# A change to a kernel

A Trainium2 kernel in Tile. Each change is traced through the code before it is run; then its result is given, and at the end why.

## The inputs

From the reference program:

~~~python
D_MODEL = 1024
BATCH = 1
SEQ = 256
DEPTH = 2
GRID_W = 64
CTX_LEN = 256
LN_EPS = 1e-5
HEAD_DIM = 64
N_HEADS_A = D_MODEL // (2 * HEAD_DIM)
V_DIM = 2 * HEAD_DIM
QK_W = N_HEADS_A * 2 * HEAD_DIM
V_W = N_HEADS_A * V_DIM
ATTN_OUT = V_W
ATTN_SCALE = HEAD_DIM ** -0.5
Q_BLOCK = 128
ROPE_BASE = 10000.0
ROPE_AXIS_PAIRS = HEAD_DIM // 4
CHUNK = 128
SGU_GROUPS = 4
SGU_W = D_MODEL // 2
SGU_GC = SGU_W // SGU_GROUPS
AB_IN = 2 * QK_W + V_W + 2 * SGU_W
AB_OUT = ATTN_OUT + SGU_W
AB_SPLITS = [QK_W, 2 * QK_W, 2 * QK_W + V_W, 2 * QK_W + V_W + SGU_W]
POOL_WINDOWS = (2, 4, 8, 16)
N_POOL_GROUPS = len(POOL_WINDOWS)
POOL_W = D_MODEL
POOL_GC = POOL_W // N_POOL_GROUPS
P_HEADS = 8
N_KEYS = 128
N_EXPERTS = N_KEYS * N_KEYS
P_TOPK = 16
D_KEY = 256
D_KEY_HALF = D_KEY // 2
PEER_BLOCK = 128
N_MIXERS = 2
N_MOBA = (DEPTH + 1) // 2
N_GDN = DEPTH // 2
MOBA_HEAD_DIM = 128
MOBA_HEADS = D_MODEL // MOBA_HEAD_DIM
MOBA_WIDTH = MOBA_HEADS * MOBA_HEAD_DIM
MOBA_BLOCK = 256
def setup_inputs(seed=0):
    out = dict(first_inputs(seed))
    for name, value in second_inputs(seed + 1).items():
        if name != "x":
            out[name + "_2"] = value
    return out
def setup_inputs(seed=0):
    import zlib
    import numpy as np
    out = dict(_drawn_inputs(seed))
    spreads = {}
    factors = {'ada_b': 2.736,
     'diff_lam': 5.426,
     'diff_norm_g': 7.489,
     'sgu_ln_g': 8.0,
     'sgu_ln_b': 29.767,
     'sgu_b': 7.094,
     'pool_scale': 4.979,
     'ln_g_2': 11.692,
     'ln_b_2': 12.06,
     'gdn_norm_w_2': 49.764}
    for name, (base, spread) in spreads.items():
        noise = np.random.default_rng([zlib.crc32(name.encode()), seed]).standard_normal(out[name].shape)
        drawn = base * np.exp(spread * noise) if base else spread * noise
        out[name] = __import__('jax').numpy.asarray(drawn.astype(out[name].dtype))
    for name, factor in factors.items():
        out[name] = (out[name] * factor).astype(out[name].dtype)
    return out
~~~

## The kernel

This version passes the check below. Parts that the changes do not touch are left out, as marked.

~~~python
import math
from contextlib import ExitStack
import numpy as np
import concourse.bass as bass
import concourse.tile as tile
from concourse import mybir
from concourse._compat import with_exitstack
from concourse.masks import make_identity
F32 = mybir.dt.float32
F32R = mybir.dt.float32r
I32 = mybir.dt.int32
U32 = mybir.dt.uint32
AF = mybir.ActivationFunctionType
ALU = mybir.AluOpType
AX = mybir.AxisListType
PSUM = bass.MemoryType.PSUM
P = 128
T = 256
NT = 2
D = 1024
KC = 8
ALPHA = 4.0 ** 0.25
LN_EPS = 1e-5
RMS_EPS = 1e-6
L2_EPS = 1e-6
LAM_INIT = 0.8 - 0.6 * math.exp(-0.3 * 0)
NE = 128
TOPK = 16
NPRE = 128
PRE_DVE = 1.6
G_STEP = 0.5
RAW = 4
WARM = (24, 16, 6)
WB = 3
class Net:
    def __init__(self, ctx, tc, a):
        self.ctx, self.tc, self.nc, self.a = ctx, tc, tc.nc, a
        ep = ctx.enter_context
        self.const = ep(tc.tile_pool(name="const", bufs=1))
        self.state = ep(tc.tile_pool(name="state", bufs=1))
        self.stream = ep(tc.tile_pool(name="stream", bufs=1))
        self.small = ep(tc.tile_pool(name="small", bufs=2))
        self.ps = ep(tc.tile_pool(name="ps", bufs=4, space=PSUM))
        self.uid = 0
        nc = self.nc
        self.ident = self.const.tile([P, P], F32, name="ident")
        make_identity(nc, self.ident)
        self.cols = self.const.tile([P, a["cols"].shape[1]], F32, name="cols")
        nc.scalar.dma_start(self.cols, a["cols"])
        self.mhalf = self.const.tile([P, 8], F32, name="mhalf")
        nc.vector.memset(self.mhalf, -0.5)
        self.dram = ep(tc.tile_pool(name="dram", bufs=1, space=bass.MemoryType.DRAM))
# ... lines 53 to 56 left out
        self.held = 0
    def nm(self, s):
        self.uid += 1
        return f"{s}{self.uid}"
    def col(self, key, i=0, n=None):
        o, w = COLS[key]
        n = w if n is None else n
        return self.cols[:, o + i:o + i + n]
    def acc(self):
        return self.ps.tile([P, 512], F32, tag="acc", name=self.nm("acc"))
    def mm(self):
        return self.ps.tile([P, 512], F32, tag="mm", name=self.nm("mm"))
    def raw(self, src, n=1024):
        r = self.stream.tile([P, 1024], F32, tag="raw", name=self.nm("raw"), bufs=RAW)
        self.nc.sync.dma_start(r[:, :n], src)
        return r
    def split_w(self, raw):
        nc = self.nc
        w1 = self.stream.tile([P, 1024], F32R, tag="w1", name=self.nm("w1"), bufs=WB)
        w2 = self.stream.tile([P, 1024], F32R, tag="w2", name=self.nm("w2"), bufs=WB)
        nc.scalar.activation(w1, raw, AF.Copy)
        nc.vector.tensor_tensor(w2, raw, w1.bitcast(F32), op=ALU.subtract)
        return w1, w2
    def weights(self, src):
        if self.pre is not None:
            w, self.pre = self.pre, None
            return w
        if self.held:
            self.held -= 1
            with self.tc.issue_after(self.tail[0]), self.tc.issue_after(self.tail[1]):
                return self.split_w(self.raw(src))
        return self.split_w(self.raw(src))
    def ahead(self, s):
        a = self.a
        src = {1: lambda: a["peer_wq"][0, 0], 2: lambda: a["pool_w_in"][0, 0], 3: lambda: a["peer_wq"][1, 0],
               4: lambda: a["moba_vz"][0, 0], 5: lambda: a["gdn_qkv"][8]}
        if s in src and s <= self.end:
            self.pre = self.split_w(self.raw(src[s]()))
    def split_a(self, pool, src, n, tag, x1=None, x2=None):
        nc = self.nc
        if x1 is None:
            x1 = pool.tile([P, n], F32R, tag=tag + "1", name=self.nm(tag))
            x2 = pool.tile([P, n], F32R, tag=tag + "2", name=self.nm(tag))
        for o in range(0, n, 512):
            s = slice(o, min(o + 512, n))
            nc.scalar.activation(x1[:, s], src[:, s], AF.Copy)
            nc.vector.tensor_tensor(x2[:, s], src[:, s], x1[:, s].bitcast(F32), op=ALU.subtract)
        return x1, x2
    def mm3(self, ps, l, r, start, stop):
        mm = self.nc.tensor.matmul
        mm(ps, l[0], r[0], start=start, stop=False)
        mm(ps, l[0], r[1], start=False, stop=False)
        mm(ps, l[1], r[0], start=False, stop=stop)
    def lin_steps(self, src, nkb, acts, pss):
        nw = self.weights(src[0])
        for kb in range(nkb):
            w, nw = nw, self.weights(src[kb + 1]) if kb + 1 < nkb else None
            for (h, t), ps in zip(acts, pss):
                for k in range(2):
                    kc = kb * 2 + k
                    self.mm3(ps, [x[:, kc, t * P:(t + 1) * P] for x in h], [x[:, k * 512:(k + 1) * 512] for x in w],
                             kc == 0, kc == nkb * 2 - 1)
            yield
    def out_steps(self, s, src, h, order=(0, 1, 2, 3), bank=None):
        pcs = self.pieces(bank or self.acc)
        n = len(order)
        seq = [(nb, i) for lo in range(2) for nb in range(2) for i in (range(n - 2 - nb) if lo == 0 else range(n - 2 - nb, n))]
        ws = {}
        def split(x):
            if x < len(seq):
                nb, i = seq[x]
                ws[x] = self.weights(src[nb, order[i]])
        def product(x, t, nb, c, ps):
            i = seq[x][1]
            w = ws[x]
            for k in range(2):
                kc = order[i] * 2 + k
                self.mm3(ps, [z[:, kc, t * P:(t + 1) * P] for z in h],
                         [z[:, k * 512 + c.start:k * 512 + c.stop] for z in w], i == 0 and k == 0, i == n - 1 and k == 1)
        split(0)
        self.mix_begin()
        for x in range(len(seq) - 2):
            split(x + 1)
            if x == len(seq) - 3:
                split(x + 2)
            for pc in pcs:
                if pc[1] == seq[x][0]:
                    product(x, *pc)
                    if seq[x] == (0, n - 1):
                        self.mix(*pc)
            yield
        x = len(seq) - 2
        self.ahead(s + 1)
        for pc in pcs:
            if pc[1] == 1:
                for y in (x, x + 1):
                    product(y, *pc)
                self.mix(*pc)
        yield
    def out_linear(self, *args):
        for _ in self.out_steps(*args):
            pass
    def lin_nat(self, src, nkb, acts, bank=None):
        pss = [(bank or self.acc)() for _ in acts]
        for _ in self.lin_steps(src, nkb, acts, pss):
            pass
        return pss
    def lin_tr(self, src, h, w=None):
        w = w or self.weights(src)
        ps = self.mm()
        for kc in range(KC):
            self.mm3(ps[:, :T], [x[:, kc * P:(kc + 1) * P] for x in w], [x[:, kc, :] for x in h], kc == 0, kc == KC - 1)
        return ps[:, :T]
    def ada_rows(self, g, late=None):
        nc = self.nc
        ps = self.acc()
        for kc in range(KC):
            if late is not None and kc == KC - 1:
                late()
            for hf in range(2):
                r = self.raw(self.a["ada"][g, kc, hf])
                for jj in range(2):
                    j = hf * 2 + jj
# ... lines 180 to 184 left out
        nc.vector.tensor_tensor(rows, ps, rows, op=ALU.add)
        pt = self.mm()
        for b in range(4):
            nc.tensor.transpose(pt[:, b * P:(b + 1) * P], rows[:, b * P:(b + 1) * P], self.ident)
        nr = 2 if g == 0 else 1
        c = self.const.tile([P, nr, 2, KC], F32, name=self.nm("adac"))
        for r in range(nr):
# ... lines 192 to 195 left out
        if g > 0:
            d = self.dram.tile([4, 512], F32, name=self.nm("adar"))
# ... lines 198 to 202 left out
    def silu_c(self, r):
        nc = self.nc
        x = self.raw(self.a["c_rows"][r:r + 1].to_broadcast([P, D]))
        cb = [self.mm() for _ in range(2)]
        for i in range(2):
            nc.scalar.activation(cb[i], x[:, i * 512:(i + 1) * 512], AF.Silu)
        return cb
    def ada_cols(self, i, cb):
        nc = self.nc
        c = self.const.tile([P, KC], F32, name=self.nm("adac"))
        part = self.small.tile([P, 2, KC], F32, tag="adap", name=self.nm("adap"))
        for k in range(KC):
# ... lines 215 to 218 left out
            if k == KC - 1:
# ... lines 220 to 222 left out
                if i % 3 == 2:
                    d = self.dram.tile([KC, P], F32, name=self.nm("adag"))
# ... lines 225 to 227 left out
    def load_gate(self, s):
        d = self.gates[s]
        self.gate = self.stream.tile([P, D], F32, tag="raw", name=self.nm("gate"), bufs=RAW)
        k = d.shape[0]
        self.nc.sync.dma_start(self.gate.rearrange("p (k c) -> p k c", k=k), d[None].to_broadcast([P, k, D // k]))
    def vec(self, i, r=0):
        return self.vecs[i, r]
    def affine(self, s):
        nc = self.nc
        ab = self.small.tile([P, 2, KC], F32, tag="ab", name=self.nm("ab"))
        g, b = self.col("ln_g", (s - 1) * KC, KC), self.col("ln_b", (s - 1) * KC, KC)
        nc.vector.scalar_tensor_tensor(ab[:, 0], self.vec(3 * s + 1), 1.0, g, op0=ALU.add, op1=ALU.mult)
        nc.vector.scalar_tensor_tensor(ab[:, 1], self.vec(3 * s + 1), 1.0, b, op0=ALU.add, op1=ALU.mult)
        nc.vector.tensor_tensor(ab[:, 1], ab[:, 1], self.vec(3 * s), op=ALU.add)
        return ab
    def rstd(self, var, n, scale, eps):
        nc = self.nc
        v = self.small.tile([P, n], F32, tag=f"rv{n}", name=self.nm("rv"), bufs=3)
        nc.vector.tensor_scalar(v, var, scale, eps, op0=ALU.mult, op1=ALU.add)
        r = self.small.tile([P, n], F32, tag=f"rs{n}", name=self.nm("rs"), bufs=3)
        nc.gpsimd.tensor_tensor(r, v, self.mhalf[:, :n], op=ALU.pow)
        return r
    def new_h(self):
        h1 = self.state.tile([P, KC, T], F32R, tag="h1", name=self.nm("h1"))
        h2 = self.state.tile([P, KC, T], F32R, tag="h2", name=self.nm("h2"))
        return h1, h2
    def pieces(self, bank, halves=True):
        cs = {(0, 0): [(0, 512)], (0, 1): [(0, 512)], (1, 0): [(0, 512)], (1, 1): [(0, 256), (256, 512)] if halves else [(0, 512)]}
        return [(t, nb, slice(*c), (bank if c[0] == 0 else self.mm)()[:, :c[1] - c[0]]) for (t, nb), l in cs.items() for c in l]
    def mix_begin(self):
        self.stat = [(self.small.tile([P, 4, 6], F32, tag="bn", name=self.nm("bn")), []) for _ in range(NT)]
        self.mom = [None, None]
    def mix(self, t, nb, c, y):
        nc = self.nc
        z, (st, n) = self.xs[t], self.stat[t]
        f = slice(nb * 512 + c.start, nb * 512 + c.stop)
        nc.vector.tensor_tensor(y, y, self.gate[:, f], op=ALU.mult)
        nc.vector.scalar_tensor_tensor(z[:, f], z[:, f], ALPHA, y, op0=ALU.mult, op1=ALU.add)
        nc.vector.bn_stats(st[:, len(n)], z[:, f])
        n.append(f)
        if t == 1 and self.mom[0] is not None:
            self.mix_end(0)
        if f.stop == D:
            mv = self.small.tile([P, 2], F32, tag="mv", name=self.nm("mv"))
            nc.vector.bn_aggr(mv, st[:, :len(n)])
            self.mom[t] = mv, self.rstd(mv[:, 1:2], 1, 1.0, LN_EPS)
            if t == 1:
                self.mix_end(1)
    def mix_end(self, t):
# ... lines 277 to 280 left out
        nmr = self.small.tile([P, 1], F32, tag="nmr", name=self.nm("nmr"))
# ... lines 282 to 289 left out
        k = (832, 704)[t]
        c = slice(k, D)
        nc.scalar.activation(z[:, c], z[:, c], AF.Identity, bias=nmr, scale=r)
        nc.gpsimd.tensor_tensor(z[:, c], z[:, c], g[:, c], op=ALU.mult)
        nc.gpsimd.tensor_tensor(z[:, c], z[:, c], b[:, c], op=ALU.add)
        c = slice(0, k)
        nc.vector.scalar_tensor_tensor(z[:, c], z[:, c], mv[:, 0:1], g[:, c], op0=ALU.subtract, op1=ALU.mult)
        nc.vector.scalar_tensor_tensor(z[:, c], z[:, c], r, b[:, c], op0=ALU.mult, op1=ALU.add)
        nc.sync.dma_start(self.a["out"][t], z)
    def keep_warm(self, ps, n):
        for _ in range(n):
            self.tc.keep_in_program_order(self.nc.tensor.matmul(ps, self.ident, self.ident, start=True, stop=True))
    def restart(self, s, pool, h=None):
        nc = self.nc
        self.held = 2 if self.pre is not None else 0
        ab = self.affine(s)
        h = h or self.new_h()
        hf = pool.tile([P, KC * T], F32, tag="b0", name=self.nm("hf")).rearrange("p (k t) -> p k t", k=KC)
        gb = pool.tile([P, 2 * D], F32, tag="b1", name=self.nm("lngb")).rearrange("p (x d) -> p x d", x=2)
        nc.sync.dma_start(gb, self.a["ln_rows"][s - 1:s].to_broadcast([P, 2, D]))
        pts = [self.mm().rearrange("p (k t c) -> p k t c", k=2, t=NT) for _ in range(KC // 2)]
        self.keep_warm(pts[0][:, 0, 0], WARM[s % 2])
        for t in range(NT):
            for q, pt in enumerate(pts):
                for k in range(2):
                    kc = q * 2 + k
                    nc.tensor.transpose(pt[:, k, t], self.xs[t][:, kc * P:(kc + 1) * P], self.ident)
        self.keep_warm(self.acc()[:, :P], WARM[2])
        for q, pt in enumerate(pts):
            kc = q * 2
            i0 = nc.scalar.activation(hf[:, kc], pt[:, 0].rearrange("p t c -> p (t c)"), AF.Identity,
                                 bias=ab[:, 1, kc:kc + 1], scale=ab[:, 0, kc:kc + 1])
            i1 = nc.vector.tensor_scalar(hf[:, kc + 1], pt[:, 1].rearrange("p t c -> p (t c)"),
                                    ab[:, 0, kc + 1:kc + 2], ab[:, 1, kc + 1:kc + 2], op0=ALU.mult, op1=ALU.add)
            for k in ((kc, kc + 1), (kc + 1, kc + 2)) if q == 0 else ((kc, kc + 2),):
                k = slice(*k)
                self.split_a(None, *(z[:, k].rearrange("p k t -> p (k t)") for z in (hf,)), (k.stop - k.start) * T, "",
                             *(z[:, k].rearrange("p k t -> p (k t)") for z in h))
        self.tail = i0.ins, i1.ins
        for t in range(NT):
            x = self.xs[t]
            nc.gpsimd.tensor_tensor(x, x, gb[:, 0], op=ALU.mult)
            nc.gpsimd.tensor_tensor(x, x, gb[:, 1], op=ALU.add)
        return h, hf
    def start(self, pool):
        nc, a = self.nc, self.a
        self.cc = pool.tile([P, KC, 32], F32, name="cc")
        nc.vector.memset(self.cc, 0.0)
        nc.scalar.activation(self.cc[:, :, 0:2], self.col("cvec").rearrange("p (k r) -> p k r", r=2), AF.Silu)
        xin = pool.tile([P, 4, D], F32, tag="V", name="xin")
        self.srcs = [xin[:, 2 * i:2 * i + 2].rearrange("p a (k t) -> p (a k) t", t=T) for i in range(2)]
        self.xs = [self.state.tile([P, D], F32, tag=f"xs{t}", name=self.nm("xs")) for t in range(NT)]
        for _ in self.ada_rows(0, lambda: self.load_in(0, "xT")):
            pass
        h = self.new_h()
        self.modulated_in(0, h)
        return h
    def load_in(self, r, n):
        x = self.srcs[r]
        for o in (0, KC // 2):
            self.nc.sync.dma_start(x[:, o:o + KC // 2], self.a[n][:, o:o + KC // 2])
    def modulated_in(self, r, h):
        sc = self.small.tile([P, KC], F32, tag="sc0", name=self.nm("sc0"))
        self.nc.vector.tensor_scalar(sc, self.vec(1, r), 1.0, None, op0=ALU.add)
        x = self.srcs[r]
        self.modulated(x, x, sc, self.vec(0, r), h)
    def modulated(self, src, f, sc, sh, h):
        nc = self.nc
        for q in range(KC // 2):
            k = 2 * q
            nc.scalar.activation(f[:, k], src[:, k], AF.Identity, bias=sh[:, k:k + 1], scale=sc[:, k:k + 1])
            k = 2 * q + 1
            nc.vector.tensor_scalar(f[:, k], src[:, k], sc[:, k:k + 1], sh[:, k:k + 1], op0=ALU.mult, op1=ALU.add)
            self.split_a(None, *(z[:, 2 * q:2 * q + 2].rearrange("p k t -> p (k t)") if z is not None else None
                                 for z in (f,)), 512, "",
                         *(z[:, 2 * q:2 * q + 2].rearrange("p k t -> p (k t)") for z in h))
    def mixer_ab(self, h, pool, bd):
# ... lines 367 to 369 left out
        hc = tuple(bd.tile([P, KC, T], F32R, name=f"c{i}") for i in range(2))
        ca = [(hc, t) for t in range(NT)]
        rope = pool.tile([P, NT, 2, 64], F32, name="rope")
        nc.sync.dma_start(rope, a["rope"])
        sgu_b = self.col("sgu_b")
        lam4 = pool.tile([P, 4, 64], F32, name="lam4")
        sgu_w = pool.tile([P, 4, P], F32, name="sgu_w")
        sgu_ln = pool.tile([P, 2, 512], F32, name="sgu_ln")
        qT = pool.tile([P, 2, 8, T], F32, name="qT")
        nc.gpsimd.memset(qT[64:128, 0], 0.0)
        nc.gpsimd.memset(qT[0:64, 1], 0.0)
        kT = pool.tile([P, 8, 2 * T], F32, name="kT")
        V = pool.tile([P, 4, D], F32, tag="V", name="V")
        def g4(n):
            return pool.tile([P, D], F32, tag="g4", name=self.nm(n), bufs=6)
        def roped(ps, t, o):
            x = ps.rearrange("p (g u f) -> p g u f", g=8, u=2)
            m = pool.tile([P, 512], F32, tag="rm", name=self.nm("rm"), bufs=2)
            o4, m4 = (z.rearrange("p (g u f) -> p g u f", g=8, u=2) for z in (o, m))
            cs, sn = (rope[:, t, i].rearrange("p (u f) -> p u f", u=2) for i in range(2))
            nc.vector.tensor_tensor(o4, x, cs[:, None].to_broadcast([P, 8, 2, 32]), op=ALU.mult)
            for u in range(2):
                nc.vector.tensor_tensor(m4[:, :, u], x[:, :, 1 - u], sn[:, None, u].to_broadcast([P, 8, 32]), op=ALU.mult)
            nc.gpsimd.tensor_tensor(o, o, m, op=ALU.add)
        def half(x, nb):
            return x[:, nb * 512:nb * 512 + 512]
        qn = [g4("qn") for _ in range(NT)]
        kn = [g4("kn") for _ in range(4)]
        for nb in range(2):
# ... lines 399 to 403 left out
        for t in range(NT):
            nc.sync.dma_start(self.xs[t], a["x"][t])
        nc.sync.dma_start(lam4, a["diff_lam"].to_broadcast([P, 4, 64]))
        nc.sync.dma_start(sgu_w, a["sgu_w"])
        nc.sync.dma_start(sgu_ln, a["sgu_ln"].to_broadcast([P, 2, 512]))
        for nb in range(2):
            for i, ps in enumerate(self.lin_nat(w[2 + nb], 4, xa + ca, self.mm)):
                if i >= 2:
                    nc.scalar.copy(half(kn[i - 2], nb), ps)
                else:
                    roped(ps, i, half(kn[2 + i], nb))
            for i, ps in enumerate(self.lin_nat(w[4 + nb], 4, ca + xa)):
                nc.scalar.copy(V[:, i, nb * 512:nb * 512 + 512], ps)
        def turn_q(nb, t):
            pt = self.mm()
            for j in range(4):
                nc.tensor.transpose(pt[:, j * P:(j + 1) * P], qn[t][:, (4 * nb + j) * P:(4 * nb + j + 1) * P], self.ident)
            for m in range(2):
                r = slice(64 * m, 64 * m + 64)
                nc.scalar.mul(qT[r, m, nb * 4:nb * 4 + 4, t * P:(t + 1) * P], pt.rearrange("p (j t) -> p j t", j=4)[r], 0.125)
        def turn_k(nb, i):
            pt = self.mm()
            for j in range(4):
                nc.tensor.transpose(pt[:, j * P:(j + 1) * P], kn[i][:, (4 * nb + j) * P:(4 * nb + j + 1) * P], self.ident)
            nc.vector.tensor_copy(kT[:, nb * 4:nb * 4 + 4, i * P:(i + 1) * P], pt.rearrange("p (j t) -> p j t", j=4))
        for nb in range(2):
# ... lines 430 to 433 left out
        u = [pool.tile([P, 512], F32, name=f"sgu_u{t}") for t in range(NT)]
        cat = pool.tile([P, 2, 12, T], F32R, name="cat")
        gv = []
        pu, pv = self.lin_nat(w[6], 4, xa), self.lin_nat(w[7], 4, xa)
        for t in range(NT):
            nc.scalar.activation(u[t], pu[t], AF.Gelu_apprx_tanh)
            v = pool.tile([P, 512], F32, tag="rm", name=f"sgu_v{t}", bufs=2)
            nc.scalar.activation(v, pv[t], AF.Gelu_apprx_tanh)
            gv.append(v)
        for t, v in enumerate(gv):
            st = self.small.tile([P, 6], F32, tag="bn1", name=self.nm("bn"))
            nc.vector.bn_stats(st, v)
            mv = self.small.tile([P, 2], F32, tag="mv", name=self.nm("mv"))
# ... lines 447 to 451 left out
        def spatial(t):
            v = gv[t]
            ps = self.acc()
            for g in range(4):
                c = slice(g * P, (g + 1) * P)
                nc.tensor.matmul(ps[:, c], sgu_w[:, g], v[:, c], start=True, stop=True)
            for g in range(4):
                c = slice(g * P, (g + 1) * P)
                nc.vector.scalar_tensor_tensor(u[t][:, c], ps[:, c], sgu_b[:, g:g + 1], u[t][:, c], op0=ALU.add, op1=ALU.mult)
        def to_cat(src, c, scale):
            pt = self.acc()
            for k in range(2):
                for t in range(NT):
                    nc.tensor.transpose(pt[:, k * T + t * P:k * T + (t + 1) * P], src(t, k), self.ident)
            cf = pool.tile([P, 512], F32, tag="rm", name=self.nm("cf"), bufs=2)
            if scale is None:
                nc.scalar.copy(cf, pt)
            else:
                nc.scalar.activation(cf, pt, AF.Identity, scale=scale)
            self.split_a(None, cf, 512, "", *(cat[:, i, c:c + 2].rearrange("p k t -> p (k t)") for i in range(2)))
        lp = pool.tile([P, 2, 64], F32, name="lp")
        nc.vector.tensor_tensor(lp, lam4[:, 0::2], lam4[:, 1::2], op=ALU.mult)
        ls = pool.tile([P, 2], F32, name="ls")
        nc.vector.tensor_reduce(ls, lp, axis=AX.X, op=ALU.add)
        nc.scalar.activation(ls, ls, AF.Exp)
        nlam = pool.tile([P, 1], F32, name="nlam")
        nc.vector.scalar_tensor_tensor(nlam, ls[:, 1:2], -LAM_INIT, ls[:, 0:1], op0=ALU.add, op1=ALU.subtract)
        ng = pool.tile([P, 1], F32, name="ng")
        nc.vector.tensor_scalar(ng, self.col("diff_norm_g"), 1.0 - LAM_INIT, None, op0=ALU.mult)
        o_sb = [g4("o_sb").rearrange("p (h e) -> p h e", h=8) for t in range(NT)]
        def probs(hd, t):
            pr = g4("pr").rearrange("p (m k) -> p m k", m=2)
            z = self.small.tile([P, 2], F32, tag="az", name=self.nm("az"), bufs=3)
            nm = self.small.tile([P, 2], F32, tag="amx", name=self.nm("amx"), bufs=3)
# ... lines 486 to 490 left out
            rz = self.small.tile([P, 2], F32, tag="arz", name=self.nm("arz"), bufs=4)
            f = self.small.tile([P, 1], F32, tag="af", name=self.nm("af"), bufs=3)
# ... lines 493 to 496 left out
        def turned(hd, t, pr, rz):
            pt = self.acc()
            for k in range(4):
                nc.tensor.transpose(pt[:, k * P:(k + 1) * P], pr[:, 0, k * P:(k + 1) * P], self.ident)
            aT = pool.tile([P, 4, P], F32, tag="aT", name=self.nm("aT"), bufs=3)
            nc.scalar.copy(aT.rearrange("p k t -> p (k t)"), pt)
            return hd, t, aT, rz
        def values(hd, t, aT, rz):
            po = self.acc()
            for k in range(4):
                nc.tensor.matmul(po[:, :P], aT[:, k], V[:, k, hd * P:(hd + 1) * P], start=k == 0, stop=k == 3)
            sq = pool.tile([P, P], F32, tag="asq", name=self.nm("asq"))
            ssq = self.small.tile([P, 1], F32, tag="assq", name=self.nm("assq"), bufs=3)
            nc.scalar.activation(sq, po[:, :P], AF.Square, scale=rz[:, 0:1], accum_out=ssq)
            r = self.rstd(ssq, 1, 1.0 / P, LN_EPS)
            nc.vector.tensor_scalar(o_sb[t][:, hd], po[:, :P], rz[:, 0:1], r, op0=ALU.mult, op1=ALU.mult)
        def ada():
            for g in (1, 2):
                yield from self.ada_rows(g)
        ada = ada()
        items = [(hd, t) for hd in range(8) for t in range(NT)]
        s1 = s2 = None
        for i in range(len(items) + 2):
            n1 = probs(*items[i]) if i < len(items) else None
            n2 = turned(*s1) if s1 else None
            if s2:
                values(*s2)
            s1, s2 = n1, n2
            next(ada, None)
            if i in (3, 4):
                spatial(i - 3)
            if i in (6, 7):
                to_cat(lambda t, k: u[t][:, (2 * (i - 6) + k) * P:(2 * (i - 6) + k + 1) * P], 8 + 2 * (i - 6), None)
            if i >= 8 and i % 4 == 0:
                to_cat(lambda t, k, q=(i - 8) // 4: o_sb[t][:, 2 * q + k], (i - 8) // 2, ng)
        for _ in ada:
            pass
        self.load_gate(0)
        ws = a["ab_w_out"]
        to_cat(lambda t, k: o_sb[t][:, 6 + k], 6, ng)
        self.out_linear(0, ws, [cat[:, i] for i in range(2)], (4, 5, 0, 1, 2, 3))
    def peer(self, li, s, pool):
        nc, a, tc = self.nc, self.a, self.tc
        U, Vt = a["peer_u"][li], a["peer_v"][li]
        sel = pool.tile([P, 4, T], F32, name=self.nm("sel"))
        spill = self.dram.tile([NPRE, P, T], F32, name=self.nm("spill"))
        h = self.new_h()
        pre = {"w": [], "next": 0, "done": 0}
        def prep():
            if pre["next"] < NPRE:
                pre["w"].append(self.split_w(self.raw(U[pre["next"]])))
                pre["next"] += 1
        def pre_tile(more=2):
            j = pre["done"]
# ... lines 551 to 557 left out
            for kc in range(KC):
                self.mm3(ps[:, :T], [x[:, kc * P:(kc + 1) * P] for x in w], [x[:, kc, :] for x in h], kc == 0, kc == KC - 1)
            while len(pre["w"]) < more and pre["next"] < NPRE:
                prep()
            ga = pool.tile([P, T], F32, tag="ga", name=self.nm("ga"), bufs=3)
            nc.scalar.activation(ga, ps[:, :T], AF.Gelu_apprx_tanh)
            nc.scalar.dma_start(spill[j], ga)
        with tc.tile_pool(name=self.nm("tk"), bufs=1) as tk:
            self.restart(s, tk, h)
            kept = self.dram.tile([NT, P, D], F32, name=self.nm("kept"))
            keys = tk.tile([P, 16, P], F32, name=self.nm("keys"))
            nc.scalar.dma_start(keys, a["peer_keys"][li])
            vals = [tk.tile([P, 16, TOPK], F32, name=self.nm("vals")) for _ in range(NT)]
            idx = [tk.tile([P, 16, TOPK], U32, name=self.nm("idx")) for _ in range(NT)]
            sc = tk.tile([P, 16, NT, P], F32, name=self.nm("sc"))
            tasks = []
            def scores(hp, qT):
                ps = self.mm()
                for t in range(NT):
                    nc.tensor.matmul(ps[:, t * P:(t + 1) * P], qT[:, t * P:(t + 1) * P], keys[:, hp], start=True, stop=True)
                nc.scalar.copy(sc[:, hp].rearrange("p t k -> p (t k)"), ps[:, :T])
                for t in range(NT):
                    tasks.append((1.3, lambda t=t: self.top16(tk, sc[:, hp, t], vals[t][:, hp], idx[t][:, hp], P)))
            prev = None
            ws = [self.weights(a["peer_wq"][li, hp]) for hp in range(2)]
            for hp in range(16):
                qT = tk.tile([P, T], F32, tag="qT", name=self.nm("qT"), bufs=2)
                nc.scalar.copy(qT, self.lin_tr(None, h, ws.pop(0)))
                if hp < 14:
                    ws.append(self.weights(a["peer_wq"][li, hp + 2]))
                elif hp == 14:
                    prep()
                if hp in (4, 5):
                    tc.keep_in_program_order(nc.scalar.dma_start(kept[hp - 4], self.xs[hp - 4]))
                if prev is not None:
                    scores(*prev)
# ... lines 594 to 607 left out
        with tc.tile_pool(name=self.nm("wp"), bufs=1) as wp:
            W = wp.tile([P, NE, T], F32, name=self.nm("W"))
            with tc.tile_pool(name=self.nm("gb"), bufs=1) as gb:
                G = 2
# ... lines 612 to 614 left out
                for n0 in range(0, T + 2 * G, G):
# ... lines 616 to 619 left out
                    if n0 < T:
                        k = n0 // G % 3
                        hot = (gb if k == 2 else self.state).tile([P, 2, 2 * G, P], F32R, tag=("xs0", "xs1", "hot")[k],
# ... lines 623 to 630 left out
                    if n0 >= 2 * G:
                        m0, hot = prev.pop(0)
                        ps = self.acc()
                        for g in range(G):
                            nc.tensor.matmul(ps[:, g * 256:(g + 1) * 256], hot[:, 0, g], hot[:, 1, 2 * g:2 * g + 2].rearrange("p x j -> p (x j)"),
# ... lines 636 to 639 left out
            with tc.tile_pool(name=self.nm("ds"), bufs=2) as dp:
                def ada_all():
                    cb = self.silu_c(li)
                    for i in range(6 + 6 * li, 12 + 6 * li):
                        yield from self.ada_cols(i, cb)
                ada = ada_all()
                npre = min(pre["done"] + 2, NPRE)
                outs = self.pieces(self.acc, False)
                nxt = {}
                def u_split(j):
                    if npre <= j < NE:
                        nxt[j] = self.split_w(self.raw(U[j]))
                def act(j):
                    ga = pool.tile([P, T], F32, tag="ga", name=self.nm("ga"), bufs=3)
                    if j < npre:
                        nc.sync.dma_start(ga, spill[j])
                    else:
                        w = nxt.pop(j)
                        ps = self.mm()
                        for kc in range(KC):
                            self.mm3(ps[:, :T], [x[:, kc * P:(kc + 1) * P] for x in w], [x[:, kc, :] for x in h],
                                     kc == 0, kc == KC - 1)
                        nc.scalar.activation(ga, ps[:, :T], AF.Gelu_apprx_tanh)
                    return ga
                def weigh(j, ga):
                    nc.vector.tensor_tensor(ga, ga, W[:, j], op=ALU.mult)
                    x1 = dp.tile([P, T], F32R, tag="x1", name=self.nm("x1"))
                    x2 = dp.tile([P, T], F32R, tag="x2", name=self.nm("x2"))
                    self.split_a(None, ga, T, "", x1, x2)
                    return x1, x2
                def vsum(j, x, v, t, nb, c, ps):
                    self.mm3(ps, [z[:, t * P:(t + 1) * P] for z in x],
                             [z[:, nb * 512 + c.start:nb * 512 + c.stop] for z in v], j == 0, j == NE - 1)
# ... lines 673 to 691 left out
                self.xs = [self.state.tile([P, D], F32, tag=f"xs{t}", name=self.nm("xs")) for t in range(NT)]
# ... lines 693 to 701 left out
    def select(self, tk, vals, idx, dst):
        nc = self.nc
        b = {}
        def begin():
            b["fidx"] = tk.tile([P, 16, TOPK], F32, tag="fidx", name=self.nm("fidx"), bufs=2)
            nc.scalar.copy(b["fidx"], idx)
            b["best"] = tk.tile([P, 8, TOPK], F32, tag="best", name=self.nm("best"), bufs=2)
            b["pos"] = tk.tile([P, 8, TOPK], U32, tag="pos", name=self.nm("pos"), bufs=2)
            b["cand"] = tk.tile([P, 8, 16, 16], F32, tag="cand", name=self.nm("cand"))
            pairs(0)
        def pairs(z):
            nc.vector.tensor_tensor(b["cand"][:, 4 * z:4 * z + 4], vals[:, 8 * z:8 * z + 8:2, :, None].to_broadcast([P, 4, 16, 16]),
                                    vals[:, 8 * z + 1:8 * z + 8:2, None, :].to_broadcast([P, 4, 16, 16]), op=ALU.add)
        def top(hd):
            self.top16(tk, b["cand"][:, hd].rearrange("p a b -> p (a b)"), b["best"][:, hd], b["pos"][:, hd], 256)
        def split():
            ab = tk.tile([P, 2, P], U32, tag="abu", name=self.nm("abu"))
            pf = b["pos"].rearrange("p h k -> p (h k)")
            nc.vector.tensor_scalar(ab[:, 0], pf, 4, None, op0=ALU.logical_shift_right)
            nc.vector.tensor_scalar(ab[:, 1], pf, 15, None, op0=ALU.bitwise_and)
            b["abf"] = tk.tile([P, 2, P], F32, tag="abf", name=self.nm("abf"))
            nc.scalar.copy(b["abf"], ab)
            b["ij"] = tk.tile([P, 3, P], F32, tag="ij", name=self.nm("ij"), bufs=2)
            gt = b["ij"][:, 2].rearrange("p (h k) -> p h k", h=8)
            best = b["best"]
            nc.vector.tensor_tensor(gt, best, best[:, :, 0:1].to_broadcast([P, 8, TOPK]), op=ALU.subtract)
            nc.scalar.activation(gt, gt, AF.Exp)
        def gates():
            gt = b["ij"][:, 2].rearrange("p (h k) -> p h k", h=8)
            gs = tk.tile([P, 8], F32, tag="gs", name=self.nm("gs"))
            nc.vector.tensor_reduce(gs, gt, axis=AX.X, op=ALU.add)
            nc.vector.reciprocal(gs, gs)
            nc.vector.tensor_tensor(gt, gt, gs[:, :, None].to_broadcast([P, 8, TOPK]), op=ALU.mult)
        def hot(x, z):
            if z == 0:
                b["oh"] = tk.tile([P, P, 16], F32, tag="oh", name=self.nm("oh"))
            r = slice(64 * z, 64 * z + 64)
            nc.vector.tensor_tensor(b["oh"][:, r], b["abf"][:, x, r, None].to_broadcast([P, 64, 16]),
                                    self.col("iota", 0, 16)[:, None].to_broadcast([P, 64, 16]), op=ALU.is_equal)
        def take(x, z):
            oh = b["oh"][:, 64 * z:64 * z + 64].rearrange("p (h k) c -> p h k c", h=4)
            nc.vector.tensor_tensor(oh, oh, b["fidx"][:, 8 * z + x:8 * z + 8:2, None, :].to_broadcast([P, 4, 16, 16]), op=ALU.mult)
        def total(x, z):
            r = slice(64 * z, 64 * z + 64)
            nc.vector.tensor_reduce(b["ij"][:, x, r], b["oh"][:, r], axis=AX.X, op=ALU.add)
        def turn():
            pt = self.mm()
            for x in range(3):
                nc.tensor.transpose(pt[:, x * P:(x + 1) * P], b["ij"][:, x], self.ident)
            pt = pt[:, :3 * P].rearrange("p (x t) -> p x t", x=3)
            nc.scalar.copy(dst[:, 0:2], pt[:, 0:2])
            g1 = tk.tile([P, P], F32R, tag="g1", name=self.nm("g1"))
            nc.scalar.copy(g1, pt[:, 2])
            nc.vector.tensor_tensor(dst[:, 3], pt[:, 2], g1.bitcast(F32), op=ALU.subtract)
            nc.vector.tensor_copy(dst[:, 2], g1.bitcast(F32))
# ... lines 757 to 761 left out
    def top16(self, pool, src, val, idx, n):
        nc = self.nc
        tmp = pool.tile([P, n], F32, tag=f"tk{n}", name=self.nm("tk"), bufs=2)
        nc.vector.max(val[:, 0:8], src)
        nc.vector.match_replace(tmp, val[:, 0:8], src, -3.0e38)
        nc.vector.max(val[:, 8:16], tmp)
        nc.vector.max_index(idx[:, 0:8], val[:, 0:8], src)
        nc.vector.max_index(idx[:, 8:16], val[:, 8:16], tmp)
    def transposed(self, pool, src, nc_, scale, dst):
        for q in range(nc_ // 2):
            self.transposed_q(pool, src, q, scale, dst)
    def transposed_q(self, pool, src, q, scale, dst, bank=None):
        nc = self.nc
        pt = (bank or self.acc)()
        for k in range(2):
            for t in range(NT):
                nc.tensor.transpose(pt[:, k * T + t * P:k * T + (t + 1) * P], src(t, 2 * q + k), self.ident)
        cf = pool.tile([P, 512], F32, tag="cf", name=self.nm("cf"), bufs=2)
        if scale is None:
            nc.scalar.copy(cf, pt)
        else:
            nc.scalar.activation(cf, pt, AF.Identity, scale=scale)
        self.split_a(None, cf, 512, "", *(d[:, 2 * q:2 * q + 2].rearrange("p k t -> p (k t)") for d in dst))
    def mixer_pool(self, h, pool):
        nc, a = self.nc, self.a
        qg = pool.tile([P, 4, NT, T], F32, name="qg")
        nc.scalar.dma_start(qg, a["pool_q"])
        xa = [(h, t) for t in range(NT)]
        hin = pool.tile([P, NT, D], F32, name="hin")
        m = [pool.tile([P, KC, T], F32R, name=f"pm{i}") for i in range(2)]
        for nb in range(2):
            for t, ps in enumerate(self.lin_nat(a["pool_w_in"][nb], 4, xa)):
                nc.scalar.copy(hin[:, t, nb * 512:nb * 512 + 512], ps)
        for q in range(4):
# ... lines 796 to 800 left out
            cf = pool.tile([P, 512], F32, tag="cf", name=self.nm("cf"), bufs=2)
# ... lines 802 to 805 left out
        for gp in range(2):
            w = self.weights(a["pool_w_grp"][gp])
            for gi in range(2):
# ... lines 809 to 815 left out
                cf = pool.tile([P, 512], F32, tag="cf", name=self.nm("cf"), bufs=2)
# ... lines 817 to 822 left out
    def moba(self, h, pool):
        nc, a = self.nc, self.a
        xa = [(h, t) for t in range(NT)]
        mask = pool.tile([P, 384], F32, name="cmask")
        nc.scalar.dma_start(mask, a["cmask"])
        V = pool.tile([P, NT, D], F32, name="mv")
        Z = pool.tile([P, NT, D], F32, name="mz")
        for nb in range(4):
# ... lines 831 to 833 left out
        o = [pool.tile([P, D], F32, name=f"mo{t}") for t in range(NT)]
        oT = tuple(pool.tile([P, KC, T], F32R, name=f"moT{i}") for i in range(2))
        cols = (slice(0, P), slice(P, 3 * P))
        def split(n):
            return self.weights(a["moba_qk"][n % 2 * 8 + n // 2]) if n < 16 else None
        def scores(hd, qk):
# ... lines 840 to 843 left out
            s = pool.tile([P, 384], F32, tag="ms", name=self.nm("ms"), bufs=3)
            nc.vector.tensor_tensor(s, ps[:, :384], mask, op=ALU.add)
            mx = self.small.tile([P, 2], F32, tag="mmx", name=self.nm("mmx"), bufs=3)
            z = self.small.tile([P, 2], F32, tag="mzz", name=self.nm("mzz"), bufs=3)
# ... lines 848 to 850 left out
            rz = self.small.tile([P, 2], F32, tag="mrz", name=self.nm("mrz"), bufs=4)
            nc.vector.reciprocal(rz, z)
            return hd, s, rz
        def turned(hd, s, rz):
            pt = self.acc()
            for i in range(3):
                nc.tensor.transpose(pt[:, i * P:(i + 1) * P], s[:, i * P:(i + 1) * P], self.ident)
            sT = pool.tile([P, 384], F32, tag="msT", name=self.nm("msT"), bufs=3)
            nc.scalar.copy(sT, pt[:, :384])
            return hd, sT, rz
        def values(hd, sT, rz):
            po = self.acc()
            hs = slice(hd * P, (hd + 1) * P)
            nc.tensor.matmul(po[:, 0:P], sT[:, 0:P], V[:, 0, hs], start=True, stop=True)
            nc.tensor.matmul(po[:, P:2 * P], sT[:, P:2 * P], V[:, 0, hs], start=True, stop=False)
            nc.tensor.matmul(po[:, P:2 * P], sT[:, 2 * P:3 * P], V[:, 1, hs], start=False, stop=True)
            for t in range(NT):
                nc.vector.scalar_tensor_tensor(o[t][:, hs], po[:, t * P:(t + 1) * P], rz[:, t:t + 1], Z[:, t, hs],
                                               op0=ALU.mult, op1=ALU.mult)
        def turn_o(q):
            self.transposed_q(pool, lambda t, k: o[t][:, k * P:(k + 1) * P], q, None, oT)
        ws = [split(0), split(1)]
        stages = {}
        for hd in range(8):
            qk = pool.tile([P, 2, T], F32, tag="mqk", name=self.nm("mqk"), bufs=3)
# ... lines 876 to 903 left out
        for _ in out:
            pass
    def gdn(self, h, hf, pool):
        nc, a, tc = self.nc, self.a, self.tc
        H = 8
        V_, A_, G_ = nc.vector, nc.scalar, nc.gpsimd
        mm_ = nc.tensor.matmul
        def pt_(shape, tag, bufs=1, dt=F32):
            return pool.tile(shape, dt, tag=tag, name=self.nm(tag), bufs=bufs)
# ... lines 913 to 994 left out
        LT = [pt_([P, NT, 4, P], f"LT{i}") for i in range(2)]
        AT = pt_([P, NT, H, 64], "AT")
        X, XT = (pt_([P, NT * D], tg).rearrange("p (t h c) -> p t h c", t=NT, h=H) for tg in ("b1", "XT"))
        vn = pt_([P, 2, H, P], "vn")
        S = pt_([P, H, P], "S")
# ... lines 1000 to 1005 left out
        def kslot(hd):
            return kq[:, hd, :, 0:4:3]
        def qslot(hd):
            return kq[:, hd, :, 1:3]
        seq = [(x, p, i) for p in range(4) for x in range(2) for i in range(2)] + [(2, p, i) for p in range(4) for i in range(2)]
        ws, ready, vs = {}, {}, {}
        def conv_split(n):
            if n < len(seq):
                x, p, i = seq[n]
                ws[n] = self.weights(a["gdn_qkv"][(8, 0, 16)[x] + 2 * p + i])
        def conv_mm(n):
            if n < len(seq):
                ready[n] = self.lin_tr(None, h, ws.pop(n))
# ... lines 1019 to 1034 left out
        def squares(ps, dst):
            for t in range(NT):
                for i in range(2):
                    sq = pt_([P, P], "osq", 2)
                    A_.activation(sq, ps[:, t, i], AF.Square, accum_out=dst[:, t, i:i + 1])
        def bank4():
            return self.acc().rearrange("p (t i c) -> p t i c", t=NT, i=2)
# ... lines 1042 to 1092 left out
        def values(p):
            pv = bank4()
            for t in range(NT):
                for i in range(2):
                    nc.tensor.transpose(pv[:, t, i], vs[2 * p + i][:, t].rearrange("p m c -> p (m c)"), self.ident)
            for t in range(NT):
                for i in range(2):
                    hd = 2 * p + i
                    A_.activation(vb[hd // 4][:, t, hd % 4], pv[:, t, i], AF.Identity, scale=beta[:, t, hd:hd + 1])
# ... lines 1102 to 1104 left out
            def prod(l, r):
                ps = self.mm().rearrange("p (i c) -> p i c", i=4)
                for i in range(4):
                    mm_(ps[:, i], l[:, i], r[:, i], start=True, stop=True)
                return ps
            def turn(t):
                V_.transpose(X[:, t, hs].rearrange("p h c -> p (h c)"), XT[:, t, hs].rearrange("p h c -> p (h c)"))
            def level(lv, t):
                lo = pt_([P, 4, P], "lo", 3)
                G_.tensor_tensor(lo, LT[hq][:, t], lmask[:, lv, None].to_broadcast([P, 4, P]), op=ALU.mult)
                return lo
# ... lines 1116 to 1134 left out
        O = {}
# ... lines 1136 to 1177 left out
        Z = pt_([P, NT * D], "b0").rearrange("p (t d) -> p t d", t=NT)
# ... lines 1179 to 1192 left out
        def zlin(nb):
            pss = [self.acc() for _ in range(NT)]
            for i, _ in enumerate(self.lin_steps(a["gdn_z"][nb], 4, [(h, t) for t in range(NT)], pss)):
                if i == 3:
                    for t in range(NT):
                        A_.activation(Z[:, t, nb * 512:nb * 512 + 512], pss[t], AF.Silu)
                yield
        def run(main, *others):
            due = [0.0] * len(others)
            for _ in main:
                for j, (gen, n) in enumerate(others):
                    due[j] += n
                    while due[j] >= 1:
                        due[j] -= 1
                        next(gen, None)
        def drain(*gens):
            for g_ in gens:
                for _ in g_:
                    pass
        def chain(*gens):
            for g_ in gens:
                yield from g_
# ... lines 1215 to 1251 left out
def tile_net(ctx: ExitStack, tc: tile.TileContext, a: dict, first=0, last=5):
    net = Net(ctx, tc, a)
    net.end = last
    for s in range(first, last + 1):
        if s == first and s > 0:
            net.debug_start(s)
        with tc.tile_pool(name=f"m{s}", bufs=1) as pool:
            if s == 0:
                with tc.tile_pool(name="in0", bufs=1) as ip:
# ... lines 1261 to 1274 left out
def pack_nat(w, kb=2, nb=512):
    k, n = w.shape
    return w.reshape(k // (128 * kb), kb, 128, n // nb, nb).transpose(3, 0, 2, 1, 4).reshape(n // nb, k // (128 * kb), 128, kb * nb)
def pack_tr(w):
    k, n = w.shape
    return w.reshape(k // 128, 128, n // 128, 128).transpose(2, 1, 0, 3).reshape(n // 128, 128, k)
def as_cols(v):
    return np.asarray(v).reshape(-1, 128).T
COL_LIST = [("cvec", 16), ("ada_b", 96), ("ln_g", 48), ("ln_b", 48), ("sgu_b", 4), ("diff_norm_g", 1), ("pool_scale", 8), ("gdn_norm_w", 1),
            ("iota", 128)]
COLS = {}
# ... lines 1286 to 1311 left out
    same = (i[:, None] // 64) == (i[None, :] // 64)
# ... lines 1313 to 1349 left out
    at = np.concatenate([i["ada_w"][1], i["ada_w_2"].transpose(1, 0, 2).reshape(D, 6 * D)], 1).T
# ... lines 1351 to 1380 left out
def kernel(**inputs):
    import concourse.bacc as _bacc
    from concourse.bass_utils import run_bass_kernel_spmd as _run
    arrays = pack(inputs)
    nc = _bacc.Bacc("TRN2", target_bir_lowering=False, num_devices=1)
    a = {k: nc.dram_tensor(k, v.shape, mybir.dt.from_np(v.dtype), kind="ExternalInput").ap() for k, v in arrays.items()}
    a["out"] = nc.dram_tensor("out", (NT, P, D), F32, kind="ExternalOutput").ap()
    with tile.TileContext(nc) as tc:
        tile_net(tc, a)
    r = _run(nc, [arrays], core_ids=[0])
    return r.results[0]["out"].reshape(1, T, D)
~~~

## The check

Each version is built for the chip and then run in the instruction-level simulator with its race detector on. The run must end, and the outputs must be finite and agree with the reference within bounds. A version can fail by a data race, a semaphore race, a deadlock, NaN or inf, wrong values, a read of memory that it has not written, or a refusal by the build. The simulator fills memory that was never written with NaN and refuses most reads of bytes that still belong to an earlier tile. Tile gives a tile its slot at its first write; tiles of one tag take their slots in the order in which the code first writes them, while other ready work may be reordered; a deadlock over slots is found when the kernel is built.

## Change 1, to the kernel above

~~~diff
--- before.py
+++ after.py
@@ -306,7 +306,7 @@
         h = h or self.new_h()
         hf = pool.tile([P, KC * T], F32, tag="b0", name=self.nm("hf")).rearrange("p (k t) -> p k t", k=KC)
         gb = pool.tile([P, 2 * D], F32, tag="b1", name=self.nm("lngb")).rearrange("p (x d) -> p x d", x=2)
-        nc.sync.dma_start(gb, self.a["ln_rows"][s - 1:s].to_broadcast([P, 2, D]))
+        self.tc.keep_in_program_order(nc.sync.dma_start(gb, self.a["ln_rows"][s - 1:s].to_broadcast([P, 2, D])))
         pts = [self.mm().rearrange("p (k t c) -> p k t c", k=2, t=NT) for _ in range(KC // 2)]
         self.keep_warm(pts[0][:, 0, 0], WARM[s % 2])
         for t in range(NT):
@@ -529,12 +529,16 @@
                 to_cat(lambda t, k: u[t][:, (2 * (i - 6) + k) * P:(2 * (i - 6) + k + 1) * P], 8 + 2 * (i - 6), None)
             if i >= 8 and i % 4 == 0:
                 to_cat(lambda t, k, q=(i - 8) // 4: o_sb[t][:, 2 * q + k], (i - 8) // 2, ng)
-        for _ in ada:
+            if i == len(items) - 1:
+                for _ in ada:
+                    pass
+                self.load_gate(0)
+                out = self.out_steps(0, a["ab_w_out"], [cat[:, i] for i in range(2)], (4, 5, 0, 1, 2, 3), self.mm)
+            if i >= len(items) - 1:
+                next(out)
+        to_cat(lambda t, k: o_sb[t][:, 6 + k], 6, ng)
+        for _ in out:
             pass
-        self.load_gate(0)
-        ws = a["ab_w_out"]
-        to_cat(lambda t, k: o_sb[t][:, 6 + k], 6, ng)
-        self.out_linear(0, ws, [cat[:, i] for i in range(2)], (4, 5, 0, 1, 2, 3))
     def peer(self, li, s, pool):
         nc, a, tc = self.nc, self.a, self.tc
         U, Vt = a["peer_u"][li], a["peer_v"][li]
@@ -566,7 +570,7 @@
             self.restart(s, tk, h)
             kept = self.dram.tile([NT, P, D], F32, name=self.nm("kept"))
             keys = tk.tile([P, 16, P], F32, name=self.nm("keys"))
-            nc.scalar.dma_start(keys, a["peer_keys"][li])
+            tc.keep_in_program_order(nc.sync.dma_start(keys, a["peer_keys"][li]))
             vals = [tk.tile([P, 16, TOPK], F32, name=self.nm("vals")) for _ in range(NT)]
             idx = [tk.tile([P, 16, TOPK], U32, name=self.nm("idx")) for _ in range(NT)]
             sc = tk.tile([P, 16, NT, P], F32, name=self.nm("sc"))
~~~

### Trace

1. The diff, hunk by hunk.
 - `restart`: the load of `gb` (tag "b1", sync queue) is wrapped in `keep_in_program_order`. Bytes and shape are the same.
 - `mixer_ab`: at `i == len(items) - 1` the rest of `ada` is drained, `load_gate(0)` is called, and a generator `out = self.out_steps(0, ..., (4, 5, 0, 1, 2, 3), self.mm)` is made. It is stepped on the last trips of the loop and drained after the last `to_cat`. The product tiles now come from tag "mm" instead of "acc".
 - `peer`: the `keys` load moves from the scalar to the sync queue and is kept in program order.

2. `restart`. The source is an input array and the destination is still `gb`. Its readers, `nc.gpsimd.tensor_tensor(x, x, gb[:, 0], ...)`, come later in the code, and Tile orders them on the write. The wrapper is already applied in the passing code to a sequence of matmuls and to a scalar-queue DMA. Nothing before the load needs a result from after it: `affine` precedes it, and the transposes that follow do not feed it. No cycle shows here.

3. Loop trips of `mixer_ab`. `items` has 8 * 2 = 16 entries and the loop runs i = 0..17. At i = 15 `out` is bound before `next(out)`, and i = 15, 16 and 17 each take one step. The later `next(ada, None)` calls on an exhausted generator return None. The comprehension `[cat[:, i] for i in range(2)]` has its own `i`, so the loop's `i` survives. All names exist before use.

4. The order of work in `out_steps`, with n = 6. For lo = 0, nb = 0 gives range(4) and nb = 1 gives range(3). For lo = 1, nb = 0 gives range(4, 6) and nb = 1 gives range(3, 6). So `seq` is:
 - x = 0..3: (0,0) (0,1) (0,2) (0,3)
 - x = 4..6: (1,0) (1,1) (1,2)
 - x = 7, 8: (0,4) (0,5)
 - x = 9..11: (1,3) (1,4) (1,5)

5. Does each step read a written part of `cat`? The chunks for x = 0 are `order[0]` = 4, so 8 and 9, written by `to_cat` at i = 6. For x = 1 they are 10 and 11, written at i = 7. For x = 2 they are 0 and 1, written at i = 8. The remaining steps run after the loop: x = 3 reads 2 and 3 (i = 12), x = 7 has `order[4]` = 2, so 4 and 5 (i = 16), and x = 8 reads 6 and 7, written by the last `to_cat`, which stands before the drain. Every chunk is written before it is read.

6. The gate and `ada`. `load_gate(0)` reads `self.gates[0]` after the drain of `ada`, as before; the filling lines in `ada_rows` are left out. The gate holds one of the four "raw" slots until the last `mix`, leaving three for weights, also as before. `self.xs` was loaded earlier, and `mix_begin` runs in the first step, before any `mix`.

7. PSUM tiles from `pieces(self.mm)`. `halves` is True, so (0,0), (0,1) and (1,0) give one piece each and (1,1) gives two: columns 0–256 and 256–512. The line `(bank if c[0] == 0 else self.mm)()` takes four tiles from `bank` and the fifth from `self.mm`. With the default that was four "acc" and one "mm". With `bank = self.mm` it is five "mm" tiles.
 The pool is `bufs=4`, so tag "mm" has four slots, one bank each; "acc" has the other four of the eight banks. Five tiles in four slots is not in itself a fault, because a slot is taken only at first write. Question: does one of the five finish before the fifth has to be written?

8. Lives of the five tiles.
 - x = 0: pieces with nb = 0 are first written: A = (0,0) and B = (1,0). Two slots are taken.
 - x = 1..3: A and B accumulate.
 - x = 4: pieces with nb = 1, in the order of `pcs`: C = (0,1), E = (1,1) first half, F = (1,1) second half. C and E take slots three and four. F finds none.
 - A and B are released only after `if seq[x] == (0, n - 1): self.mix(*pc)`, that is at x = 8, once the blocks of x = 7 and x = 8 are added.
 So F's first matmul waits for the mix of A at x = 8.

9. Can the work of x = 7 and 8 go ahead of F? Other ready work may be reordered, and A's matmuls do not read F. They do read `ws[7]` and `ws[8]`. Each comes from `split_w`, tags "w1" and "w2", with `bufs=WB` and `WB = 3`.
 The product of x = 4 on F reads w4, that of x = 5 on F reads w5, that of x = 6 on F reads w6. F accumulates through `mm3` from w4's block on, and none of these matmuls can run while F has no slot. So w4, w5 and w6 all stay held: three of three slots.
 The tile w7, whose first write is `nc.scalar.activation(w1, raw, AF.Copy)`, needs a fourth slot. Tiles of one tag are first written in code order, so w7 follows w6 and cannot take a slot until w4 is released.

10. The cycle, closed. F waits for A's bank. A's release waits for `mix` after x = 8, and so for the products of x = 7. Those wait for w7, and w7 waits for w4 to be read by F. No outside instruction frees a link: the other "mm" users of this mixer are earlier in the code, and freeing "acc" banks does not help F. Could `self.pre` supply w7? `weights` uses it at most once and then clears it, on the first `split(0)`, so not at x = 7. `ahead` comes only after the loop over x, so it is no way out.
 A smaller order would have differed. With n = 4 only one nb = 1 block, (1,0), precedes the end of nb = 0, so one weight tile is held and two slots remain for the others. Here three blocks precede it, exactly `WB`.

11. Does the loop interleaving alter this? The three steps inside the loop cover x = 0..2 and touch only A and B, beside two free "mm" slots. The stall lies at x = 4..7, in the drain. It depends on slot counts, not on timing.

12. `peer`. `keys` is a [128, 16, 128] fp32 load from an input, with no transpose and no cast. The Trainium skill's DMA page says that a plain load may be issued from SP as well as from ACT, and that both are hardware descriptor generation. The consumer in `scores` is ordered by Tile on the DMA's completion. No fault appears.

13. Weighing. The operands are legal and the `cat` reads are ordered. The fault is the move of the output products onto "mm": five live tiles in four slots, with the three weight slots pinned by the starved fifth. It follows on every schedule that keeps first writes in code order, and a deadlock over slots is found at build, before any value exists. The forecast is a deadlock reported when the kernel is built.

Verdict before the run: it deadlocks (chance of passing: 4 in 100).

### Result

The version deadlocked.

~~~text
DeadlockException: Deadlock detected!
Tile w1493_2135 (needed by I-2137, InstActivation from kernel.py::77) is waiting for a slot of tag 'w1' of pool 'stream' (bufs=3); all of that tag's slots are held by w1484_2069, w1487_2087, w1490_2111.
Tile mm452_1953 (needed by I-2103, InstMatmult from kernel.py::107) is waiting for a slot of tag 'mm' of pool 'ps' (bufs=4); all of that tag's slots are held by mm448_1949, mm449_1950, mm450_1951, mm451_1952.
Tile raw501_2199 (needed by I-2200, InstDMACopy from kernel.py::71) is waiting for a slot of tag 'raw' of pool 'stream' (bufs=4); all of that tag's slots are held by gate447_1947, raw492_2133, raw495_2157, raw498_2175.
If the tiles on a line above must be live at the same time, raise bufs= for their tag or give some of them another tag.
  line 1392, in kernel: with tile.TileContext(nc) as tc:
~~~

## Trying a fix

Steps 7 to 10 hold. F is mm452_1953, kept out by mm448_1949 to mm451_1952; w1493_2135 is w7, kept out by w1484_2069, w1487_2087 and w1490_2111. The raw line follows from these. The second-half pieces must leave "mm", while early A and B stay off "acc".

~~~diff
--- before.py
+++ after.py
@@ -534,5 +534,6 @@
                     pass
                 self.load_gate(0)
-                out = self.out_steps(0, a["ab_w_out"], [cat[:, i] for i in range(2)], (4, 5, 0, 1, 2, 3), self.mm)
+                banks = iter((self.mm, self.acc) * 2)
+                out = self.out_steps(0, a["ab_w_out"], [cat[:, i] for i in range(2)], (4, 5, 0, 1, 2, 3), lambda: next(banks)())
             if i >= len(items) - 1:
                 next(out)
~~~

The four calls of the bank come in the order (0,0), (0,1), (1,0), (1,1), so A and B take "mm" and C and E take "acc". With F that is three "mm" and two "acc" tiles, each tag within four, so w4 can be released. C and E are first written after the last to_cat. The early steps leave "acc" to the attention. The remaining risk is a hidden fault at the program-order DMAs or in left-out lines. Chance of passing: 88 in 100.

The patched version passed the check.

The pass confirms that three "mm" and two "acc" tiles break the cycle; the patched version was not run on a chip. It cures the fault and keeps the early steps, giving up two "acc" slots to the later ones. "The second-half pieces must leave "mm"" is too strong: F stays there, and moving one would bring the count to four. No run tested whether A and B need to avoid "acc".

## Why change 1 failed

The deciding rule, that a tile waits for a slot of its own tag, is in the message. Before the change the first four pieces (three whole, one half) came from "acc" and only the fifth from "mm", so each tag had room for its share and the fifth piece could read its weights.

On a chip. The build stops while the instructions are being ordered, so no program exists and nothing reaches a chip.

The trace in hindsight. The forecast of a deadlock was right, and steps 7 to 10 decided it.

One detail is false. Step 10 says that `self.pre` is cleared "on the first `split(0)`"; `lin_nat` already calls `weights` earlier in `mixer_ab`, so any prepared pair is gone before `out_steps` starts. The conclusion that it cannot serve x = 7 stands. Step 6 leans on left-out lines of `ada_rows`, and says so. The deadlock could not test steps 2, 5 and 12, since it stopped the build. The patched version passed with those lines of the change in place, which agrees with all three.

To carry over. When a change moves accumulators to another PSUM tag, count every tile of that tag live at once, including any the helper already took from it. Then check whether the release of one needs an input whose slots are held by the work of the starved one.
